# A change to a kernel

A Trainium2 kernel in raw Bass. Each change is traced through the code before it is run; then its result is given, and at the end why.

## The inputs

From the reference program:

~~~python
D_MODEL = 1024
BATCH = 1
SEQ = 512
DEPTH = 2
HEAD_DIM = 64
ROT_DIM = HEAD_DIM // 4
ROPE_THETA = 500000.0
A_HEADS = (D_MODEL // 2) // (2 * HEAD_DIM)
B_HEADS = (D_MODEL // 2) // HEAD_DIM
KV_LORA = D_MODEL // 4
IDX_HEADS = 4
IDX_DIM = 64
TOPK_MAX = 256
QBLOCK = 128
C_WIDTH = D_MODEL // 2
CONV_W = 3
POOL_WINDOWS = (2, 4, 8, 16)
POOL_WIDTH = D_MODEL // 2
POOL_GROUP = POOL_WIDTH // len(POOL_WINDOWS)
MEM_LEN = 256
X_HEADS = 4
X_HEAD_DIM = D_MODEL // 8
D_FF = 4 * D_MODEL
EPS = 1e-6
N_EVEN = (DEPTH + 1) // 2
N_ODD = DEPTH // 2
EVEN_SPLITS = (A_HEADS * 2 * HEAD_DIM, A_HEADS * 2 * HEAD_DIM, A_HEADS * 2 * HEAD_DIM,
               B_HEADS * HEAD_DIM, KV_LORA, IDX_HEADS * IDX_DIM, IDX_DIM, IDX_HEADS)
EVEN_IN = sum(EVEN_SPLITS)
ODD_SPLITS = (C_WIDTH, C_WIDTH, C_WIDTH, POOL_WIDTH)
ODD_IN = sum(ODD_SPLITS)
DEPTH_2 = 1
MIX_WIDTH = D_MODEL
MLSTM_WIDTH = MIX_WIDTH // 2
ATTN_WIDTH = MIX_WIDTH - MLSTM_WIDTH
MLSTM_HEADS = 4
MLSTM_QKV_BLOCK = 4
def setup_inputs(seed=0):
    out = dict(first_inputs(seed))
    for name, value in second_inputs(seed + 1).items():
        if name != "x":
            out[name + "_2"] = value
    return out
def setup_inputs(seed=0):
    import zlib
    import numpy as np
    out = dict(_drawn_inputs(seed))
    spreads = {}
    factors = {'g_xattn': 8.0,
     'g_mem': 5.953,
     'gq_x': 8.0,
     'gk_x': 8.0,
     'g_kv_b': 5.274,
     'gq_b': 8.0,
     'gk_b': 7.635,
     'g_kidx': 3.253,
     'pool_scale': 3.425,
     'b_ada_2': 6.75,
     'norm1_g_2': 8.0,
     'conv_b_2': 8.0,
     'b_igate_2': 171.256,
     'b_fgate_2': 3.873,
     'mlstm_norm_g_2': 64.0,
     'mlstm_skip_2': 8.0,
     'q_norm_g_2': 8.0,
     'k_norm_g_2': 8.0,
     'rel_bias_2': 8.0,
     'norm2_g_2': 8.0,
     'b_router_2': 22.88}
    for name, (base, spread) in spreads.items():
        noise = np.random.default_rng([zlib.crc32(name.encode()), seed]).standard_normal(out[name].shape)
        drawn = base * np.exp(spread * noise) if base else spread * noise
        out[name] = jnp.asarray(drawn.astype(out[name].dtype))
    for name, factor in factors.items():
        out[name] = (out[name] * factor).astype(out[name].dtype)
    return out
~~~

## The kernel

This version passes the check below. Parts that the changes do not touch are left out, as marked.

~~~python
from contextlib import ExitStack
import numpy as np
import concourse.bass as bass
from concourse import mybir
F32 = mybir.dt.float32
I32 = mybir.dt.int32
ACT = mybir.ActivationFunctionType
ALU = mybir.AluOpType
AX = mybir.AxisListType
P = 128
SEQ = 512
NT = SEQ // P
D = 1024
# ... lines 14 to 23 left out
FE = 2048
# ... lines 25 to 28 left out
    def up(self):
        self.g.totals[self.name] += 1
        return self.sem
    def at(self, n):
        return self.sem, self.base + n
# ... lines 34 to 51 left out
        self.psum = ctx.enter_context(nc.psum_tensor("banks", [P, 8, BANK], F32))
# ... lines 53 to 56 left out
    def counter(self, name):
        return Counter(self, name)
# ... lines 59 to 136 left out
def add_and_turn(g, act, gain, arrived):
# ... lines 138 to 144 left out
    added, turned, moved_v, moved_a = (g.counter(s) for s in ("x_added", "x_turned", "x_moved_v", "x_moved_a"))
    with ExitStack() as ctx:
# ... lines 147 to 152 left out
        def _(pe):
            def turn(t):
                pe.wait_ge(*added.at(NT + t + 1))
                if t >= 2:
                    pe.wait_ge(*moved_v.at(t - 1))
                    pe.wait_ge(*moved_a.at(t - 1))
                for k in range(KD):
                    mm = nc.tensor.transpose(g.psum[:, 2 * (t % 2) + k // 4, (k % 4) * P:(k % 4) * P + P],
                                             g.x[:, t, k * P:k * P + P], g.ident[:])
                mm.then_inc(turned.up(), 1)
# ... lines 163 to 177 left out
        def _(dve):
            def move(t):
                dve.wait_ge(*turned.at(t + 1))
                for half in range(2 if t == NT - 1 else 1):
                    ins = nc.vector.tensor_tensor(g.hT[:, 4 * half:4 * half + 4, t * P:t * P + P],
                                                  g.psum[:, 2 * (t % 2) + half, :].rearrange("p (k s) -> p k s", k=4),
                                                  gain[:, 4 * half:4 * half + 4].unsqueeze(2).to_broadcast([P, 4, P]),
                                                  ALU.mult)
                ins.then_inc(moved_v.up(), 1)
# ... lines 187 to 195 left out
        def _(act_eng):
# ... lines 197 to 200 left out
            def move(t):
                act_eng.wait_ge(*turned.at(t + 1))
                for k in range(4, KD):
                    ins = nc.scalar.activation(g.hT[:, k, t * P:t * P + P],
                                               g.psum[:, 2 * (t % 2) + 1, (k - 4) * P:(k - 4) * P + P], ACT.Copy,
                                               scale=gain[:, k:k + 1])
                ins.then_inc(moved_a.up(), 1)
# ... lines 208 to 227 left out
        self.summed, self.mixed, self.early_done, self.late_done, self.added = (g.counter("fold_" + n) for n in (
            "summed", "mixed", "early", "late", "added"))
# ... lines 230 to 241 left out
        bank = self.g.psum[:, self.BANK_OF[name], :]
# ... lines 243 to 303 left out
    def add(self, dve, p, names, scale=None):
# ... lines 305 to 325 left out
def fold_and_turn(g, act, gain, per, entry, scale=None, order=None):
    nc = g.nc
    turned, moved_v, moved_a = (g.counter(s) for s in ("x_turned", "x_moved_v", "x_moved_a"))
    at = g.taken
    with ExitStack() as ctx:
# ... lines 331 to 337 left out
        def _(pe):
            def turn(t, half, bank):
                pe.wait_ge(*fold.ready(t))
                for k in range(4):
                    mm = nc.tensor.transpose(g.psum[:, bank, k * P:k * P + P],
                                             g.x[:, t, (4 * half + k) * P:(4 * half + k + 1) * P], g.ident[:])
                mm.then_inc(turned.up(), 1)
            def unit(n):
                if n:
                    pe.wait_ge(*moved_a.at(n))
# ... lines 348 to 360 left out
            pe.wait_ge(*moved_a.at(4))
# ... lines 362 to 367 left out
        def _(dve):
            def move(t, bank):
                dve.wait_ge(*turned.at(2 * t + 1))
                nc.vector.tensor_tensor(g.hT[:, 0:4, t * P:t * P + P],
                                        g.psum[:, bank, :].rearrange("p (k s) -> p k s", k=4),
                                        gain[:, 0:4].unsqueeze(2).to_broadcast([P, 4, P]),
                                        ALU.mult).then_inc(moved_v.up(), 1)
# ... lines 375 to 394 left out
        def _(act_eng):
# ... lines 396 to 399 left out
            def move(t, half, bank):
                act_eng.wait_ge(*turned.at(2 * t + half + 1))
                for k in range(4):
                    ka = 4 * half + k
                    ins = nc.scalar.activation(g.hT[:, ka, t * P:t * P + P], g.psum[:, bank, k * P:k * P + P],
                                               ACT.Copy, scale=gain[:, ka:ka + 1])
                ins.then_inc(moved_a.up(), 1)
# ... lines 407 to 414 left out
def attend_steps(g, name, steps, probs, keyed, scale, lag, entry, rows=None, beside=None):
    nc = g.nc
    S, B = len(steps), 4
    ops = []
    for s, step in enumerate(steps):
        if step["opens"]:
            ops.append([])
        ops[-1].append(s)
# ... lines 423 to 425 left out
    s_scores, s_peak, s_probs, s_mixed, s_turned, s_out, s_read, s_copied_a, s_copied_v = (g.counter(n) for n in (
        "scores", "peak", "probs", "mixed", "turned", "out", "out_read", "moved_a", "moved_v"))
    s_joined, s_squared, s_scaled, s_rows_turned = (g.counter(n) for n in ("joined", "squared", "scaled", "x_turned"))
    s_rows_a, s_rows_v = g.counter("rows_moved_a"), g.counter("rows_moved_v")
    by_dve = [st["apart"] and s % 2 for s, st in enumerate(steps)]
    def wait_copied(eng, s, e):
        n = sum(by_dve[:s + 1])
        if e and by_dve[s]:
# ... lines 434 to 439 stand in the diff
        at = 0 if step["apart"] else (s - ops[op_of[s]][0]) * P
        return (keyed[op_of[s] % 2][:, e, 0:n, at:at + P],
                g.psum[:, 4 + e, 0:step["nk"]].rearrange("p (j q) -> p j q", q=P))
    with ExitStack() as ctx:
# ... lines 444 to 455 left out
        def _(pe):
            def scores(s):
# ... lines 458 to 464 left out
            def turn(s):
                step = steps[s]
                if step["apart"]:
                    pe.wait_ge(*s_probs.at(s + 1))
                else:
                    pe.wait_ge(*s_mixed.at(mixed_before[s]))
                for e in range(2):
                    if s:
                        wait_copied(pe, s - 1, e)
                    for j in range(step["nk"] // P):
                        mm = nc.tensor.transpose(g.psum[:, 4 + e, j * P:j * P + P], probs[:, s % B, e, j * P:j * P + P],
                                                 g.ident[:])
                    mm.then_inc(s_turned.up(), 1)
            def values(v):
                step = steps[ops[v][-1]]
                if beside and v == 1:
                    pe.wait_ge(*beside["moved"])
# ... lines 482 to 496 left out
                            mm = nc.tensor.matmul(g.psum[64 * e:64 * e + 64, 6 + v % 2, a:2 * P], step["v"][e][j],
                                                  held[:, e, j, a:2 * P], start=(j == 0), stop=(j == n - 1))
# ... lines 499 to 510 stand in the diff
                    pe.wait_ge(*s_peak.at(S))
                    pe.wait_ge(*s_scaled.at(NT))
                    for c in range(4):
                        for i in range(NT):
                            mm = nc.tensor.transpose(g.psum[:, c, i * P:i * P + P], rows["x"][:, i, c * P:c * P + P],
                                                     g.ident[:])
                        mm.then_inc(s_rows_turned.up(), 1)
        @block.vector
        def _(dve):
            v_ = nc.vector
            def peak(s):
                step = steps[s]
# ... lines 523 to 528 stand in the diff
                    ins = v_.tensor_tensor_reduce(probs[:, s % B, e, 0:step["nk"]],
                                                  g.psum[:, (s % 2) * 2 + e, 0:step["nk"]], step["bias"][e], -scale,
                                                  -NEG * 10, ALU.add, ALU.min, st[:, s % 8, 1, e:e + 1])
                ins.then_inc(s_peak.up(), 1)
            def mix(s):
# ... lines 534 to 541 left out
                ins.then_inc(s_mixed.up(), 1)
# ... lines 543 to 547 left out
            def finish(v):
                step = steps[ops[v][-1]]
                ps = g.psum[:, 6 + v % 2, :]
                if not step["apart"]:
                    dve.wait_ge(*s_out.at(v + 1))
                    v_.tensor_copy(step["out"], ps[:, 0:2 * P]).then_inc(s_read.up(), 1)
                    return
                r = st[:, v % 8, 3, :]
                dve.wait_ge(*s_probs.at(v + 1))
                g.vlink(v_.reciprocal(r, st[:, v % 8, 2, :]))
                g.vlink(v_.tensor_tensor(r, r, signs, ALU.mult))
                dve.wait_ge(*s_out.at(v + 1))
                g.vlink(v_.tensor_scalar(step["out"], ps[:, 0:P], r[:, 0:1], None, ALU.mult))
                v_.scalar_tensor_tensor(step["out"], ps[:, P:2 * P], r[:, 1:2], step["out"], ALU.mult,
                                        ALU.add).then_inc(s_read.up(), 1)
# ... lines 563 to 574 left out
            if rows:
                v_.memset(signs[:, 0:1], 1.0)
                v_.tensor_copy(signs[:, 1:2], g.neg_lam[:])
                g.vlink(v_.scalar_tensor_tensor(gains[:, 0:P], g.ident[:], rows["factor"], rows["gain"], ALU.mult,
                                                ALU.mult))
                v_.tensor_reduce(gain_col, gains[:, 0:P], AX.X, ALU.add).then_inc(s_joined.up(), 1)
# ... lines 581 to 588 stand in the diff
                    finish(last_of[s - lag - 2])
                if rows:
                    if s == apart + lag + 3:
# ... lines 592 to 598 left out
        def _(act):
# ... lines 600 to 607 left out
            def copy_turned(s, e):
# ... lines 609 to 611 left out
                if beside and s == ops[1][0] and e == 0:
                    act.wait_ge(*beside["free"])
                o, i = into(s, e)
                nc.scalar.activation(o, i, ACT.Copy).then_inc(s_copied_a.up(), 1)
            def square(v):
                act.wait_ge(*s_read.at(v + 1))
                if v:
                    act.wait_ge(*s_squared.at(v))
                h, i = divmod(v, NT)
                nc.scalar.activation(gains[:, 0:P], steps[v]["out"], ACT.Square,
# ... lines 622 to 636 stand in the diff
                for c in (0, 1):
                    act.wait_ge(*s_rows_turned.at(c + 1))
                    nc.scalar.activation(rows["out"][:, c, :], g.psum[:, c, :], ACT.Copy, scale=gain_col).then_inc(
                        s_rows_a.up(), 1)
        if beside:
            @block.gpsimd
            def _(pool):
                beside["pool"](pool)
COLS = dict(g_mix=0, g_xattn=16, g_mem=32, g_mlp=48, conv_w=64, pool_scale=76, conv_w_2=80, conv_b_2=100, norm1_g_2=104,
            norm2_g_2=112, mlstm_norm_g_2=120, mlstm_skip_2=124, q_norm_g_2=128, k_norm_g_2=129)
COL_SPLIT, COL_ROWS = 104, 130
ROW_GAINS = (("gq_a", 64), ("gk_a", 64), ("gq_b", 64), ("gk_b", 64), ("g_kidx", 64), ("g_sub_a", 128), ("g_kv_b", 256),
             ("gq_x", 256), ("gk_x", 256))
COL_VECTORS = tuple(COLS)
# ... lines 651 to 655 left out
    g.hT = g.sb("hT", [P, KD, SEQ])
    g.ident = g.sb("ident", [P, P])
    g.causal = g.sb("causal", [P, SEQ])
    g.zero = g.sb("zero", [P, 1])
    g.cols = g.sb("cols", [P, COL_ROWS])
# ... lines 661 to 663 left out
    g.row_stats = g.sb("row_stats", [P, 5, NT])
# ... lines 665 to 667 left out
    at = 0
# ... lines 669 to 673 left out
def opening(g, keys, kw, cq, spare):
# ... lines 675 to 685 left out
    made, zeroed, reduced, expo, dist_done, dist_added, cols_turned = (g.counter(n) for n in (
        "made", "zeroed", "reduced", "expo", "dist_done", "dist_added", "cols_turned"))
    turned, mem_squared, x_squared, krow_v, krow_a, key_squared, keyed = (g.counter(n) for n in (
        "turned", "mem_squared", "x_squared", "krow_v", "krow_a", "key_squared", "keyed"))
    scaled, x_scaled = g.counter("mem_scaled"), g.counter("x_scaled")
    free = {"v": g.counter("free_v"), "a": g.counter("free_a")}
    g.opening_free, g.row_stored, g.made = free, dist_written, made
# ... lines 693 to 703 left out
    moved = [u for u, un in enumerate(units) if un[0] not in ("kv", "in")]
# ... lines 705 to 709 left out
    with ExitStack() as ctx:
# ... lines 711 to 714 left out
        ang, turns, rest = (g.sb(n, [P, NT, 8], ctx=ctx) for n in ("angle", "turns", "rest"))
# ... lines 716 to 721 left out
        both = g.sb("key_gains", [P, 2, P], ctx=ctx)
# ... lines 723 to 728 left out
        def scale(kind, j):
# ... lines 730 to 821 left out
        def _(dve):
            v = nc.vector
            def evacuate(u):
                kind, i, j = units[u]
                wait_source(dve, u)
                src = source(u)
# ... lines 828 to 907 left out
        def _(act):
            def evacuate(u):
                kind, i, j = units[u]
                wait_source(act, u)
                src = source(u)
# ... lines 913 to 993 left out
    q_moved, squared, summed, sums_read, scored, peaked = (g.counter(n) for n in (
        "q_moved", "squared", "summed", "sums_read", "scored", "peaked"))
    exped, normed, turned, moved_v, moved_a, valued, y_moved = (g.counter(n) for n in (
        "exped", "normed", "turned", "moved_v", "moved_a", "valued", "y_moved"))
# ... lines 998 to 1038 left out
            def turn(h):
                if h:
                    pe.wait_ge(*moved_v.at(h))
                    pe.wait_ge(*moved_a.at(h))
                for i in range(NT):
                    pe.wait_ge(*normed.at(NT * h + i + 1))
                    for j in range(2):
                        mm = nc.tensor.transpose(g.psum[:, 4 + j, i * P:i * P + P],
                                                 probs[:, h % 2, i, j * P:j * P + P], g.ident[:])
                mm.then_inc(turned.up(), 1)
# ... lines 1049 to 1106 left out
            def move(h):
                dve.wait_ge(*turned.at(h + 1))
                if h >= 2:
                    dve.wait_ge(*valued.at(h - 1))
                nc.vector.tensor_copy(pT[:, h % 2, 0, :], g.psum[:, 4, :]).then_inc(moved_v.up(), 1)
# ... lines 1112 to 1146 left out
            def move(h):
                act.wait_ge(*turned.at(h + 1))
                if h >= 2:
                    act.wait_ge(*valued.at(h - 1))
                nc.scalar.activation(pT[:, h % 2, 1, :], g.psum[:, 5, :], ACT.Copy).then_inc(moved_a.up(), 1)
# ... lines 1152 to 1171 left out
def up_folded(g, u, t1, t2, t4, beside=None):
# ... lines 1173 to 1181 left out
    tokens, mixed, early_done, late_done, copied = (g.counter("fold_" + s) for s in (
        "summed", "mixed", "early", "late", "added"))
# ... lines 1184 to 1191 left out
    def part(b, r, a):
        return u[:, 4 * b + 2 * r:4 * b + 2 * r + 2, a * half:a * half + half]
# ... lines 1194 to 1344 left out
    return dict(pe=down_pe, dve=down_dve, built=built.at(6 * n))
# ... lines 1346 to 1356 left out
def index_select(g, dve, relued, read, wi, bias, scratch, small, topk=P):
# ... lines 1358 to 1382 left out
    tt, ts, stt = nc.vector.tensor_tensor, nc.vector.tensor_scalar, nc.vector.scalar_tensor_tensor
    step(lambda i: tt(isc[i], isc[i], g.causal[:, (NT - 1 - i) * P:SEQ], ALU.add))
    for r8 in range(topk // 8):
        src = work if r8 else isc
# ... lines 1387 to 1422 left out
    free = {e: g.counter("ei_free_" + e) for e in "va"}
# ... lines 1424 to 1429 left out
    turns = {"iT": [(ckT[:, k, :], [cq[:, i, k * P:k * P + P] for i in range(NT)]) for k in range(2)] +
                   [(qiT[:, k, :], [cq[:, i, 256 + k * P:256 + k * P + P] for i in range(NT)]) for k in range(2)] +
                   [(kiT[:], [ki2[:, i, :] for i in range(NT)])]}
# ... lines 1433 to 1482 left out
        def turn(name):
            for c, (out, _) in enumerate(turns[name]):
                if who[where[name, c]] == "v":
                    wait_done(dve, (name, c))
                    v.tensor_copy(out, g.psum[:, where[name, c] % 8, :]).then_inc(free["v"].up(), 1)
# ... lines 1488 to 1575 left out
        bias = g.sb("e_bias", [P, 1152], ctx=ctx)
# ... lines 1577 to 1619 left out
def odd_mixer(g):
# ... lines 1621 to 1630 left out
    tokens, mixed, early_done, late_done, copied = (g.counter("fold_" + s) for s in (
        "summed", "mixed", "early", "late", "added"))
    fold_v, fold_a, fold_squares = g.counter("x_moved_v").total(), g.counter("x_moved_a").total(), g.act_n
    opened, built, scaled, convolved, written, joined = (g.counter(s) for s in (
        "x_added", "x_turned", "x_moved_v", "probs", "freed_a", "joined"))
# ... lines 1636 to 1640 left out
    with ExitStack() as ctx:
        yT = g.sb("o_yT", [P, KD, SEQ], ctx=ctx)
        with ExitStack() as c2:
# ... lines 1644 to 1656 left out
            def part(b, r, a):
                return into[b][:, 2 * r:2 * r + 2, a * half:a * half + half]
# ... lines 1659 to 1856 left out
            def _(act):
# ... lines 1858 to 1867 left out
                for m in range(NT):
                    act.wait_ge(*mixed_pool.at(m + 1))
                    at = COLS["pool_scale"] + m
                    nc.scalar.activation(yT[:, 4 + m, :], g.psum[:, pool_banks[m], :], ACT.Copy,
                                         scale=g.cols[:, at:at + 1]).then_inc(written.up(), 1)
# ... lines 1873 to 1902 left out
def joined(inputs):
    def row(names):
        return np.concatenate([np.asarray(inputs[n], np.float32).reshape(-1) for n in names])
    cols = [np.asarray(inputs[n], np.float32).reshape(-1) for n in COL_VECTORS]
    cols = np.concatenate([np.tile(c, 2) if c.size < P else c for c in cols]).reshape(COL_ROWS, P)
    return {"col_vectors": cols,
            "row_vectors": row([n for n, _ in ROW_GAINS])[None], "lambda_vectors": row(LAMBDAS)[None]}
def modulation_parts(g, arena, mod):
# ... lines 1911 to 1913 left out
    silued, added = g.counter("c_silu"), g.counter("mod_added")
# ... lines 1915 to 1918 left out
    rows = t["w_ada_2"][0].rearrange("(k p) n -> p k n", p=P)
# ... lines 1920 to 1950 left out
def second_inputs(g, u, mod, aq, head_sums, square, diag, st, sums, turned_parts, entry):
# ... lines 1952 to 1959 left out
    columns, columns_read, columns_summed, gates, gates_v, gates_a = (g.counter(n) for n in (
# ... lines 1961 to 1963 left out
    squared, scaled, turned, moved_v, moved_a, aq_squared, aq_read, aq_moved = (g.counter(n) for n in (
        "squared", "scaled", "turned", "moved_v", "moved_a", "aq_squared", "aq_read", "aq_moved"))
    parts = (0, 1, 3, 4)
    rows = [(2, 0), (2, 1), (5, 0), (5, 1)]
# ... lines 1968 to 1976 left out
    def _(pe):
# ... lines 1978 to 1989 left out
        def turn(t, half, bank):
            pe.wait_ge(*scaled.at(t + 1))
            for k in range(4):
                ka = 4 * half + k
                mm = nc.tensor.matmul(g.psum[:, bank, k * P:k * P + P], g.x[:, t, ka * P:ka * P + P], diag[:, t, :],
                                      start=True, stop=True)
            mm.then_inc(turned.up(), 1)
# ... lines 1997 to 2037 left out
    def _(dve):
        v = nc.vector
        def norm(t):
# ... lines 2041 to 2044 left out
            for i in (t, t + 1):
                v.tensor_scalar(diag[:, i, :], g.ident[:], rstd[:, i:i + 1], None, ALU.mult).then_inc(scaled.up(), 1)
        def move(t, bank):
            dve.wait_ge(*turned.at(2 * t + 1))
            for k in range(4):
                ins = v.tensor_scalar(g.hT[:, k, t * P:t * P + P], g.psum[:, bank, k * P:k * P + P],
                                      g.modc[:, 1, k:k + 1], g.modc[:, 0, k:k + 1], ALU.mult, ALU.add)
            ins.then_inc(moved_v.up(), 1)
# ... lines 2053 to 2072 left out
        for i in (0, 2):
            dve.wait_ge(*gates.at(i + 1))
# ... lines 2075 to 2103 left out
    def _(act):
        for i in (1, 3):
            act.wait_ge(*gates.at(i + 1))
            nc.scalar.activation(row(i), g.psum[:, 3 + i, :], ACT.Copy).then_inc(gates_a.up(), 1)
        def squares(t):
# ... lines 2109 to 2111 left out
            nc.scalar.activation(square, g.x[:, t, :], ACT.Square, accum_out=total[:, t:t + 1]).then_inc(
                squared.up(), 1)
        def move(t, half, bank):
            act.wait_ge(*turned.at(2 * t + half + 1))
            for k in range(4):
                ka = 4 * half + k
                ins = nc.scalar.activation(g.hT[:, ka, t * P:t * P + P], g.psum[:, bank, k * P:k * P + P],
                                           ACT.Identity, bias=g.modc[:, 0, ka:ka + 1], scale=g.modc[:, 1, ka:ka + 1])
            ins.then_inc(moved_a.up(), 1)
# ... lines 2121 to 2131 left out
        for m in range(NT):
# ... lines 2133 to 2135 left out
            nc.scalar.activation(square[:, (m % 2) * BANK:(m % 2) * BANK + BANK], g.psum[:, 3 + m, :],
                                 ACT.Square).then_inc(aq_squared.up(), 1)
            nc.scalar.activation(aq[:, m, :], g.psum[:, 3 + m, :], ACT.Copy).then_inc(aq_moved.up(), 1)
    return aq_moved
def mixed_inputs(g, arena, part, oT, xcT, aq, ak, av, qkT, hr, head_sums, bias, bias_landed, aq_moved):
    nc, t = g.nc, g.t
    down_done = g.tiles - NT
    xmT, w1, vx = part(10240, 4, SEQ), part(12288, NT, SEQ), part(14336, NT, 4, P + 1)
# ... lines 2144 to 2155 stand in the diff
    qT, kT = qkT[:, 0:4, :], qkT[:, 4:8, :]
    w = [xmT, w1]
    scan = [(h, d) for h in range(4) for d in range(2)]
    N = len(scan)
    first = g.taken
    base = {}
    for name in ("xm", "o", "ak", "av"):
        base[name] = g.tiles
        g.tiles += NT
        g.done_at.append(g.tiles)
    g.taken = first + 4
    group = {n: first + i for i, n in enumerate(("xm", "o", "ak", "av"))}
    gates_landed, blocks_landed = g.sem("gates_landed"), g.sem("blocks_landed")
    zeroed, packed, gated, logf, lned, scanned, gates_turned, gates_moved, built = (g.counter(n) for n in (
        "zeroed", "packed", "gated", "logf", "lned", "scanned", "gates_turned", "gates_moved", "built"))
    xm_moved, summed, silued, made, q_moved, k_moved, v_moved, o_moved, skipped = (g.counter(n) for n in (
        "xm_moved", "summed", "silued", "made", "q_moved", "k_moved", "v_moved", "o_moved", "skipped"))
    s_s, s_m, s_diff, s_exp, s_w, s_mask, s_num, s_fin, filled, f_squared, f_read, h_squared, h_read = (
# ... lines 2174 to 2179 stand in the diff
        return g.psum[:, 5:7, :].rearrange("p b (t c) -> p b t c", t=2)[:, :, :, c0:c1]
    block = g.block
    @block.sync
    def _(sp):
# ... lines 2184 to 2188 left out
        with nc.allow_non_contiguous_dma(reason="four biases of four bytes each"):
            for i, (name, d) in enumerate((("b_igate_2", 0), ("b_igate_2", 1), ("b_fgate_2", 0), ("b_fgate_2", 1))):
                sp.dma_start(gate_bias[32 * i:32 * i + 4, :],
# ... lines 2192 to 2201 stand in the diff
        for i in range(3):
            for h in range(4):
                o = w_diag[:, i, h].rearrange("p (b j) -> p b j", j=4)
                src = w_blk[:, i, h].unsqueeze(1).to_broadcast([P, 32, 4])
                g.plink(nc.gpsimd.affine_select(out=o, in_=src, compare_op=ALU.is_ge, fill=0.0, base=0,
# ... lines 2207 to 2209 left out
        for s in range(4 * N):
# ... lines 2211 to 2217 left out
    def _(pe):
# ... lines 2219 to 2227 left out
        def blocks(h):
            for what in range(3):
# ... lines 2230 to 2242 left out
                mm.then_inc(made.up(), 1)
        def numerator(n):
            h, d = scan[n]
            pe.wait_ge(*s_mask.at(4 * n + 4))
            if n >= 1:
                pe.wait_ge(*s_fin.at(n))
            for tt in range(NT):
                js = range(0, tt + 1) if d == 0 else range(tt, NT)
                o = numbers(0, P + 1)[:, tt // 2, tt % 2, :]
                for j in js:
                    mm = nc.tensor.matmul(o, w[n % 2][:, j, tt * P:tt * P + P], vx[:, j, h, :], start=(j == js[0]),
                                          stop=(j == js[-1]))
            mm.then_inc(s_num.up(), 1)
# ... lines 2256 to 2264 left out
        mm.then_inc(gated.up(), 1)
# ... lines 2266 to 2283 left out
        pe.wait_ge(*o_moved.at(1))
        across("o", ws, 3, 5)
        for n, (h, d) in enumerate(scan):
# ... lines 2287 to 2308 left out
            else:
                pe.wait_ge(*o_moved.at(3))
# ... lines 2311 to 2314 left out
            if n == 1:
                pe.wait_ge(*o_moved.at(4))
            if n:
                numerator(n - 1)
        def turn(i):
            x, c = turns[i]
            if x is hr:
                pe.wait_ge(*h_scaled.at(c + 1))
            if i == 0:
                pe.wait_ge(*filled.at(N))
            elif i == 1:
# ... lines 2326 to 2341 stand in the diff
        q_gain, k_gain = (g.cols[:, COLS[n]:COLS[n] + 1] for n in ("q_norm_g_2", "k_norm_g_2"))
        v.tensor_tensor(gain, q_gain, k_gain, ALU.mult).then_inc(gain_made.up(), 1)
        g.vlink(v.memset(wp, 0.0))
# ... lines 2345 to 2350 left out
        for m in range(4):
            x, c = xmT[:, m, :], xcT[:, m, :]
            taps = [g.cols[:, COLS["conv_w_2"] + 4 * j + m:COLS["conv_w_2"] + 4 * j + m + 1] for j in range(5)]
# ... lines 2354 to 2361 left out
            ins.then_inc(summed.up(), 1)
        dve.wait_ge(*gated.at(1))
# ... lines 2364 to 2384 left out
        for h in range(4):
            u = 3 * h + 1
            dve.wait_ge(*made.at(u + 1))
# ... lines 2388 to 2390 left out
        at = g.psum[:, 4, 0:256].rearrange("p (t d x) -> p t d x", d=2, x=32)[:, :, :, 0:4]
# ... lines 2392 to 2402 left out
        def weigh(s):
# ... lines 2404 to 2408 left out
            if n >= 2:
                dve.wait_ge(*s_num.at(n - 1))
            v.tensor_tensor(w[n % 2][:, j, p:z], e[:, s % 2, p:z], g.psum[:, j, p:z], ALU.mult).then_inc(s_w.up(), 1)
        def finish(n):
            h, d = scan[n]
            dve.wait_ge(*s_num.at(n + 1))
            sums = numbers(P, P + 1)[:, :, :, 0]
            low, inv = (den[:, i, :].rearrange("p (b t) -> p b t", b=2) for i in range(2))
            en = enT[:, :, d, h].rearrange("p (b t) -> p b t", b=2)
            g.vlink(v.scalar_tensor_tensor(low, sums, -1.0, en, ALU.mult, ALU.max))
            g.vlink(v.tensor_tensor(low, sums, low, ALU.max))
            g.vlink(v.reciprocal(inv, low))
            if d == 0:
                o = hr[:, :, h * P:h * P + P].rearrange("p (b t) c -> p b t c", b=2)
                ins = v.tensor_tensor(o, numbers(0, P), inv.unsqueeze(3).to_broadcast([P, 2, 2, P]), ALU.mult)
            else:
                for tt in range(NT):
                    o = hr[:, tt, h * P:h * P + P]
                    ins = v.scalar_tensor_tensor(o, numbers(0, P)[:, tt // 2, tt % 2, :], den[:, 1, tt:tt + 1], o,
                                                 ALU.mult, ALU.add)
            ins.then_inc(s_fin.up(), 1)
            dve.wait_ge(*s_fin.at(n + 1))
        def head_scale(h):
            dve.wait_ge(*h_squared.at(h + 1))
            v.tensor_reduce(hst[:, 0, :], hr_square, AX.X, ALU.add).then_inc(h_read.up(), 1)
            dve.wait_ge(*h_read.at(h + 1))
            g.vlink(v.tensor_scalar(hst[:, 1, :], hst[:, 0, :], ROOT / P, ROOT * EPS, ALU.mult, ALU.add))
            rsqrt(g, hst[:, 2, :], hst[:, 1, :], hst[:, 3, :])
            o = hr[:, :, h * P:h * P + P]
            v.tensor_tensor(o, o, hst[:, 2, :].unsqueeze(2).to_broadcast([P, NT, P]), ALU.mult).then_inc(
                h_scaled.up(), 1)
        for s in range(4 * N + 1):
# ... lines 2441 to 2447 left out
            if s % 4 == 0 and s >= 8:
                finish(s // 4 - 2)
# ... lines 2450 to 2455 left out
                dve.wait_ge(*f_read.at(NT))
                scales()
            if s == 4 * 6 + 1:
# ... lines 2459 to 2466 stand in the diff
            act.wait_ge(g.tiles_done, base["xm"] + m + 1)
            nc.scalar.activation(xmT[:, m, :], g.psum[:, m, :], ACT.Copy).then_inc(xm_moved.up(), 1)
        def silu(m):
            act.wait_ge(*summed.at(m + 1))
            b = COLS["conv_b_2"] + m
            nc.scalar.activation(xcT[:, m, :], xcT[:, m, :], ACT.Silu, bias=g.cols[:, b:b + 1]).then_inc(
                silued.up(), 1)
        def take_blocks(h):
            u = 3 * h
            act.wait_ge(*made.at(u + 1))
            nc.scalar.activation(qT[:, h, :], g.psum[:, u % 4, :], ACT.Copy).then_inc(q_moved.up(), 1)
            act.wait_ge(*made.at(u + 3))
            nc.scalar.activation(vx[:, :, h, 0:P], g.psum[:, (u + 2) % 4, :].rearrange("p (t e) -> p t e", e=P),
                                 ACT.Copy).then_inc(v_moved.up(), 1)
        def take_o(m, bank):
            act.wait_ge(g.tiles_done, base["o"] + m + 1)
            nc.scalar.activation(oT[:, m, :], g.psum[:, bank, :], ACT.Sigmoid).then_inc(o_moved.up(), 1)
# ... lines 2484 to 2492 left out
        g.alink(nc.scalar.activation(eg, eg, ACT.Exp, scale=-1.0))
        nc.scalar.activation(eg, eg, ACT.Ln, bias=1.0).then_inc(lned.up(), 1)
# ... lines 2495 to 2506 left out
        act.wait_ge(*made.at(12))
        for m in range(4):
            c = COLS["mlstm_skip_2"] + m
            nc.scalar.activation(xcT[:, m, :], xcT[:, m, :], ACT.Copy, scale=g.cols[:, c:c + 1]).then_inc(
                skipped.up(), 1)
        act.wait_ge(*scanned.at(1))
        for n, (h, d) in enumerate(scan):
            for s in range(4 * n, 4 * n + 4):
                p, z = span(d, s % 4)
                act.wait_ge(*s_diff.at(s + 1))
                nc.scalar.activation(e[:, s % 2, p:z], e[:, s % 2, p:z], ACT.Exp, scale=-1.0).then_inc(s_exp.up(), 1)
            if n % 2 and n > 2:
                act.wait_ge(*s_fin.at(n - 1))
                if n > 3:
                    act.wait_ge(*h_read.at(n // 2 - 1))
                nc.scalar.activation(hr_square, hr[:, :, (n // 2 - 1) * P:(n // 2) * P], ACT.Square).then_inc(
# ... lines 2523 to 2525 left out
            if name == "ak":
                if m:
                    act.wait_ge(*f_read.at(m))
                nc.scalar.activation(ak_square, g.psum[:, 7, :], ACT.Square).then_inc(f_squared.up(), 1)
            elif m == 0:
                act.wait_ge(*f_read.at(NT))
            nc.scalar.activation((ak if name == "ak" else av)[:, m, :], g.psum[:, 7, :], ACT.Copy).then_inc(
                filled.up(), 1)
        def move(i):
            x, c = turns[i]
            act.wait_ge(*turned.at(i + 1))
            if x is aq:
                ins = nc.scalar.activation(qkT[:, c, :], g.psum[:, banks[i], :], ACT.Copy)
            elif x is ak:
                ins = nc.scalar.activation(qkT[:, 4 + c, :], g.psum[:, banks[i], :], ACT.Copy, scale=gain)
            else:
                n = COLS["mlstm_norm_g_2"] + c
# ... lines 2543 to 2581 stand in the diff
    first = g.taken
    base = g.tiles
    g.tiles += 2 * NT
# ... lines 2585 to 2589 left out
    x_turned, x_moved, logits_done, constant_done, weights_scaled, scaled, peaked, exponents, shares, shares_turned = (
        g.counter(n) for n in ("x_turned", "x_moved_a", "scored", "made", "weighted", "scaled",
                               "peak", "probs", "normed", "headed"))
    numbered, cut, cut_turned, marked, summed, ranked = (g.counter(n) for n in (
        "num", "exped", "rooted", "masked", "summed", "counted"))
# ... lines 2595 to 2599 left out
    at = [3 * D]
# ... lines 2601 to 2608 left out
    marks, ranks, before, total, logits = take(NT, 2, E), take(NT, 2, E), take(NT - 1, 2, E), take(E), take(NT, E)
    bias, sums, share = take(NT), take(NT), take(NT)
# ... lines 2611 to 2630 left out
    def tensor(pe):
# ... lines 2632 to 2650 left out
        def turn_shares(m):
            pe.wait_ge(*shares.at(m + 1))
            nc.tensor.transpose(g.psum[0:E, 7, m * P:m * P + P], aff[:, m, :], g.ident[:]).then_inc(
# ... lines 2654 to 2677 left out
        for u in range(2 * NT):
# ... lines 2679 to 2681 left out
            for k in range(KD):
                between(u, k)
                if u == 0 and k < HALF:
                    pe.wait_ge(*late["rows_gated"].at(k + 1))
# ... lines 2686 to 2731 left out
    def vector(dve):
        v = nc.vector
        def add_unit(u):
            m, b = u // 2, u % 2
            dve.wait_ge(g.tiles_done, base + u + 1)
            cols = slice(b * BANK, b * BANK + BANK)
# ... lines 2738 to 2823 left out
def experts(g, late, mod, gate2, out):
# ... lines 2825 to 2835 left out
    rows = out[0].rearrange("(t p) d -> p t d", p=P)
# ... lines 2837 to 2839 left out
    earlier = [(g0 + (s - g0) % RING) // RING for s in range(RING)] + [0] * RING
# ... lines 2841 to 2855 left out
        at = {}
# ... lines 2857 to 2888 left out
    xc, sg, y, h2, hot, gated, slot, aff, pos = (late[n] for n in ("xc", "sg", "y", "h2", "hot", "gated", "slot", "aff",
                                                                   "pos"))
    hT = mod[:, 0:FE].rearrange("p (f s) -> p f s", s=P)
# ... lines 2892 to 2927 left out
        for c, (at, n) in enumerate(cuts):
# ... lines 2929 to 2933 left out
    def _(pe):
# ... lines 2935 to 2944 left out
        def pair_of_groups(part, i, j, bank, lhs, start, stop, gathered=False):
# ... lines 2946 to 2982 left out
        def turn(i, b):
            pe.wait_ge(s_hid.sem, i * nf + (s_hid.base + b + 1))
            if b >= 2:
                pe.wait_ge(s_copy.sem, i * nf + (s_copy.base + b - 1))
            for c in range(4):
                mm = nc.tensor.transpose(g.psum[:, 4 + b % 2, c * P:c * P + P], hid[:, b % 2, c * P:c * P + P],
                                         g.ident[:])
            mm.then_inc(s_turn.up(), 1)
# ... lines 2991 to 3004 left out
        def scatter(i, u):
            if u >= 2:
                pe.wait_ge(s_add.sem, i * 2 * NT + (s_add.base + u - 1 - 2 * NT))
            tt, c = u // 2, u % 2
# ... lines 3009 to 3085 left out
    def _(act):
# ... lines 3087 to 3105 left out
        at, n = cuts[2]
        for tt in range(0, NT, 2):
            act.wait_ge(s_add.sem, (pairs - 1) * 2 * NT + (s_add.base + 2 * NT + tt + 1))
            act.dma_start(rows[:, tt, at:at + n], g.x[:, tt, at:at + n]).then_inc(written, 16)
    @block.vector
    def _(dve):
# ... lines 3112 to 3125 left out
        def add(i, u):
            tt, c = u // 2, u % 2
# ... lines 3128 to 3131 left out
        def last_add(c):
            at, n = cuts[c]
            for tt in range(NT):
                dve.wait_ge(s_back.sem, (pairs - 1) * 2 * NT + (s_back.base + c * NT + tt + 1))
                xs = g.x[:, tt, at:at + n]
                nc.vector.tensor_tensor(xs, g.psum[:, last_banks[c][tt], 0:n], xs, ALU.add).then_inc(
# ... lines 3138 to 3190 left out
def second_block(g, out):
# ... lines 3192 to 3196 left out
    with ExitStack() as ctx:
        arena = g.sb("second_arena", [P, ARENA], ctx=ctx)[:]
        def part(at, *shape):
            n = int(np.prod(shape))
            names = " ".join("abcd"[:len(shape)])
            return arena[:, at:at + n].rearrange(f"p ({names}) -> p {names}", **dict(zip("abcd", shape)))
# ... lines 3203 to 3205 left out
        aq = part(18100, NT, BANK)
        head_sums = g.sb("s_head_stats", [P, 4, 32], ctx=ctx)
        aq_moved = second_inputs(g, u, mod, aq, head_sums, part(16384, D), part(17408, NT, P), part(17920, 4, NT),
                                 part(18100, 2, 4, 2, P), part(17936, 160), entry)
        av, qkT, ak, hr = part(0, NT, BANK), part(2048, KD, SEQ), part(6144, NT, BANK), part(8192, NT, BANK)
        oT, xcT = (mod[:, a * D:(a + 2) * D].rearrange("p (h s) -> p h s", h=4) for a in (0, 3))
        bias = part(10240, 8, 896)
        bias_landed = [g.sem(f"distance_bias_landed_{i}") for i in range(3)]
# ... lines 3214 to 3220 stand in the diff
                      v=[[av[:, j, (2 * p + e) * 64:(2 * p + e) * 64 + 64] for j in range(NT)] for e in range(2)],
# ... lines 3222 to 3230 stand in the diff
        stats = head_sums.rearrange("p a b -> p (a b)")
        late = dict(two_slots=arena[:, 0:8192], slots=[arena[:, i * 4096:(i + 1) * 4096] for i in range(3)] + [flat(g.hT)], h2=part(12288, NT, D),
                    xT=part(16384, 12, P), y=arena[:, 16384:16384 + D], xc=part(17408, KD, P),
                    slot=arena[:, 18432:18432 + CAP], hot=part(18496, NT, P), gated=part(19008, NT, P),
                    sg=arena[:, 19520:19520 + SEQ], aff=stats[:, 0:NT * EXPERTS].rearrange("p (t e) -> p t e", t=NT),
                    pos=stats[:, NT * EXPERTS:2 * NT * EXPERTS].rearrange("p (t e) -> p t e", t=NT),
                    rows_gated=memory_rows["gated"], read=g.counter("out_read").total(), out=g.counter("out").total())
# ... lines 3238 to 3254 left out
def halves(w):
    l, rows, cols = w.shape
    w = w.reshape(l, 2, rows // (4 * P), 2, P, cols)
    return np.ascontiguousarray(w.transpose(0, 2, 4, 1, 3, 5)).reshape(l, rows // (4 * P), P, 4 * cols)
def packed(w, narrow=False):
    _, e, rows, cols = w.shape
# ... lines 3261 to 3291 left out
~~~

## The check

Each version is built for the chip and then run in the instruction-level simulator with its race detector on. The run must end, and the outputs must be finite and agree with the reference within bounds. A version can fail by a data race, a semaphore race, a deadlock, NaN or inf, wrong values, a read of memory that it has not written, or a refusal by the build. The simulator fills memory that was never written with NaN and refuses most reads of bytes that still belong to an earlier tile.

## Change 1, to the kernel above

~~~diff
--- before.py
+++ after.py
@@ -434,6 +434,8 @@
             eng.wait_ge(*s_copied_v.at(n))
         else:
             eng.wait_ge(*s_copied_a.at(2 * s + e + 1 - sum(by_dve[:s])))
+    if beside:
+        beside["follow"](s_mixed)
     def into(s, e):
         step = steps[s]
         n = step["nk"] // P
@@ -499,12 +501,16 @@
                 mm.then_inc(s_out.up(), 1)
             entry(pe)
             for s in range(S + lag + 1):
+                if beside and s == 1:
+                    beside["free_banks"](pe)
                 if s < S:
                     scores(s)
-                if beside and s == 1:
-                    beside["pe"](pe)
+                if beside and s < 2:
+                    beside["pe"][s](pe)
                 if 0 <= s - lag < S:
                     turn(s - lag)
+                if beside and s == 2:
+                    beside["pe"][s](pe)
                 if s - lag - 1 in last_of:
                     values(last_of[s - lag - 1])
                 if rows and s == S:
@@ -523,6 +529,8 @@
                 dve.wait_ge(*s_scores.at(s + 1))
                 if s >= B:
                     dve.wait_ge(*s_turned.at(2 * (s - B) + 2))
+                if beside and s == 2:
+                    dve.wait_ge(*beside["turned"])
                 for e in range(2):
                     if "ready" in step:
                         dve.wait_ge(*step["ready"][e])
@@ -581,8 +589,12 @@
             for s in range(S + lag + 2):
                 if s < S:
                     peak(s)
+                if beside and s == 0:
+                    beside["dve"][0]()
                 if 1 <= s <= S:
                     mix(s - 1)
+                if beside and s == 1:
+                    beside["dve"][1]()
                 if 0 <= s - lag < S and by_dve[s - lag]:
                     copy_turned(s - lag)
                 if s - lag - 2 in last_of:
@@ -622,15 +634,17 @@
                                      accum_out=total[:, 4 * i + h:4 * i + h + 1]).then_inc(s_squared.up(), 1)
             if rows:
                 act.wait_ge(*s_joined.at(1))
-            if beside:
-                beside["act"](act)
             for s in range(S + lag):
                 if s >= lag:
                     copy_turned(s - lag, 0)
                     if not by_dve[s - lag]:
                         copy_turned(s - lag, 1)
+                if beside and s == 2:
+                    beside["act"][2](act)
                 if s < S:
                     exponent(s)
+                if beside and s < 2:
+                    beside["act"][s](act)
                 if rows and 0 <= s - lag - 3 < apart:
                     square(s - lag - 3)
             if rows:
@@ -2144,12 +2158,12 @@
     e = part(16400, 2, SEQ)
     mrow = arena[0:64, 17424:17424 + SEQ]
     aT, enT = part(17936, NT, 2, 4), part(17968, NT, 2, 4)
-    den, hst = part(18000, 2, NT), part(18008, 4, NT)
+    den, hst = part(18000, 2, NT), g.row_stats
     w_diag, w_blk = part(12288, 3, 4, P), part(13824, 3, 4, 4)
     wp, gw, pre, gate_bias = part(6144, KD, P), part(7168, KD, 16), part(7296, SEQ), part(7808, 1)
     gain = part(18030, 1)
-    turns = [(x, c) for c in range(4) for x in (aq, ak)] + [(hr, c) for c in range(3)]
-    banks = [7, 4, 0, 1, 2, 3, 7, 4, 0, 1, 2]
+    turns = [(x, c) for c in range(4) for x in (aq, ak)] + [(hr, c) for c in range(4)]
+    banks = [7, 4, 0, 1, 2, 3, 7, 4, 7, 6, 7, 7]
     f, eg, cum, a = (arena[0:64, i * SEQ:i * SEQ + SEQ] for i in range(4))
     nm = arena[0:64, 8192:8192 + SEQ]
     ak_square, hr_square = part(0, SEQ), g.causal[:].rearrange("p (t d) -> p t d", t=NT)
@@ -2174,6 +2188,7 @@
         g.counter(n) for n in ("scores", "mrow", "diff", "exp", "weighted", "masked", "num", "finished", "filled",
                                        "f_squared", "f_read", "h_squared", "h_read"))
     turned, moved, gain_made, h_scaled = (g.counter(n) for n in ("turned", "moved_a", "gain_made", "joined"))
+    then = {}
     def span(d, j):
         return (j * P, SEQ) if d == 0 else (0, (j + 1) * P)
     def numbers(c0, c1):
@@ -2192,10 +2207,11 @@
                              t[name][0, d].rearrange("(h o) -> h o", o=1)).then_inc(gates_landed, 16)
         g.prefetch(sp, g.taken)
         sp.wait_ge(g.copied, 16)
-        sp.wait_ge(*s_num.at(N))
         for h in range(8):
+            if h in (0, 2):
+                sp.wait_ge(*s_num.at(N - 1 if h == 0 else N))
             src = bass.AP(g.distances.tensor, g.distances[h].offset + 127, [[1023, P], [1, 896]])
-            sp.dma_start(bias[:, h, :], src).then_inc(bias_landed[min((h + 2) // 3, 2)], 16)
+            sp.dma_start(bias[:, h, :], src).then_inc(bias_landed[min(h // 2, 2)], 16)
     @block.gpsimd
     def _(pool):
         pool.wait_ge(blocks_landed, 48)
@@ -2326,16 +2342,23 @@
                 pe.wait_ge(*s_diff.at(4 * N))
             elif i < 6:
                 pe.wait_ge(*s_w.at(4 * N - 5 + i))
+            elif banks[i] == 6:
+                pe.wait_ge(*s_fin.at(N))
             else:
-                pe.wait_ge(*moved.at(i - 5))
+                pe.wait_ge(*moved.at(max(j for j in range(i) if banks[j] == banks[i]) + 1))
             for tt in range(NT):
                 mm = nc.tensor.transpose(g.psum[:, banks[i], tt * P:tt * P + P], x[:, tt, c * P:c * P + P], g.ident[:])
             mm.then_inc(turned.up(), 1)
-        for i in range(3):
+        for i in range(8):
             turn(i)
-        numerator(N - 1)
-        for i in range(3, len(turns)):
-            turn(i)
+        def last_numerator(pe):
+            numerator(N - 1)
+        def three_rows(pe):
+            for i in range(8, 11):
+                turn(i)
+        def last_row(pe):
+            turn(11)
+        then["pe"] = (last_numerator, three_rows, last_row)
     @block.vector
     def _(dve):
         v = nc.vector
@@ -2459,8 +2482,7 @@
                 scale_rows(ak)
             if s % 8 == 7 and s > 8:
                 head_scale(s // 8 - 1)
-        finish(N - 1)
-        head_scale(3)
+        then["dve"] = (lambda: finish(N - 1), lambda: head_scale(3))
     @block.scalar
     def _(act):
         def take_xm(m):
@@ -2543,39 +2565,36 @@
                 ins = nc.scalar.activation(g.hT[:, c, :], g.psum[:, banks[i], :], ACT.Copy, scale=g.cols[:, n:n + 1])
             ins.then_inc(moved.up(), 1)
         act.wait_ge(*gain_made.at(1))
-        for i in range(5):
+        for i in range(8):
             move(i)
-        act.wait_ge(*s_fin.at(N))
-        act.wait_ge(*h_read.at(3))
-        nc.scalar.activation(hr_square, hr[:, :, 3 * P:4 * P], ACT.Square).then_inc(h_squared.up(), 1)
-        for i in range(5, len(turns)):
-            move(i)
-    return dict(turns=moved.at(len(turns)), skipped=skipped.at(4), gates=o_moved.at(4), scaled=h_scaled.at(4),
-                finished=s_fin.at(N))
-def last_head(g, hr, xcT, oT, before):
+        def two_rows(act):
+            move(8)
+            act.wait_ge(*s_fin.at(N))
+            act.wait_ge(*h_read.at(3))
+            nc.scalar.activation(hr_square, hr[:, :, 3 * P:4 * P], ACT.Square).then_inc(h_squared.up(), 1)
+            move(9)
+        then["act"] = (two_rows, lambda act: move(10), lambda act: move(11))
+    return dict(then, rows=[moved.at(9 + h) for h in range(4)], scores=(moved.at(4), moved.at(6)),
+                skipped=skipped.at(4), gates=o_moved.at(4), turned=turned.at(len(turns)), moved=moved.at(len(turns)))
+def gated_heads(g, xcT, oT, before):
     nc = g.nc
-    turned, moved, added, gated = (g.counter(n) for n in ("made", "skipped", "summed", "rows_gated"))
-    def on_tensor(pe):
-        pe.wait_ge(*before["scaled"])
-        for tt in range(NT):
-            mm = nc.tensor.transpose(g.psum[:, 7, tt * P:tt * P + P], hr[:, tt, 3 * P:4 * P], g.ident[:])
-        mm.then_inc(turned.up(), 1)
-    def on_scalar(act):
-        c = COLS["mlstm_norm_g_2"] + 3
-        act.wait_ge(*turned.at(1))
-        nc.scalar.activation(g.hT[:, 3, :], g.psum[:, 7, :], ACT.Copy, scale=g.cols[:, c:c + 1]).then_inc(moved.up(), 1)
+    added, gated = (g.counter(n) for n in ("summed", "rows_gated"))
+    mixed = []
+    def follow(counter):
+        mixed.append(counter)
     def on_pool(pool):
-        pool.wait_ge(*before["turns"])
         pool.wait_ge(*before["skipped"])
         pool.wait_ge(*before["gates"])
+        pool.wait_ge(*mixed[0].at(1))
         for h in range(4):
-            if h == 3:
-                pool.wait_ge(*moved.at(1))
+            pool.wait_ge(*before["rows"][h])
             nc.gpsimd.tensor_tensor(g.hT[:, h, :], g.hT[:, h, :], xcT[:, h, :], ALU.add).then_inc(added.up(), 1)
         for h in range(4):
             pool.wait_ge(*added.at(h + 1))
+            pool.wait_ge(*mixed[0].at(6 + h))
             nc.gpsimd.tensor_tensor(g.hT[:, h, :], g.hT[:, h, :], oT[:, h, :], ALU.mult).then_inc(gated.up(), 1)
-    return dict(pe=on_tensor, act=on_scalar, pool=on_pool, moved=moved.at(1), free=added.at(4), gated=gated)
+    return dict(before, follow=follow, free_banks=lambda pe: pe.wait_ge(*before["scores"][1]), pool=on_pool,
+                free=added.at(4), gated=gated)
 def close_parts(g, late, mod):
     nc, t = g.nc, g.t
     E, HALF = EXPERTS, KD // 2
@@ -3214,7 +3233,7 @@
         moved = mixed_inputs(g, arena, part, oT, xcT, aq, ak, av, qkT, hr, head_sums, bias, bias_landed, aq_moved)
         QT, KT = qkT[:, 0:4, :], qkT[:, 4:8, :]
         def landed(h):
-            return bias_landed[min((h + 2) // 3, 2)], (16, 48, 64)[min((h + 2) // 3, 2)]
+            return bias_landed[min(h // 2, 2)], (32, 32, 64)[min(h // 2, 2)]
         steps = [dict(apart=False, opens=i % 2 == 0, nk=SEQ, q=[QT[64 * e:64 * e + 64, p, i * P:i * P + P] for e in range(2)],
                       k=[KT[64 * e:64 * e + 64, p, :] for e in range(2)],
                       bias=[bias[:, 2 * p + e, 384 - P * i:896 - P * i] for e in range(2)],
@@ -3222,9 +3241,8 @@
                       out=g.hT[:, 4 + p, (i - 1) * P:(i + 1) * P], ready=[landed(2 * p + e) for e in range(2)],
                       **{"from": [0] * NT}) for p in range(4) for i in range(NT)]
         def turns_moved(pe):
-            pe.wait_ge(*moved["turns"])
-            pe.wait_ge(*moved["finished"])
-        memory_rows = last_head(g, hr, xcT, oT, moved)
+            pe.wait_ge(*moved["scores"][0])
+        memory_rows = gated_heads(g, xcT, oT, moved)
         attend_steps(g, "s_att", steps, part(6144, 4, 2, BANK),
                      [a.rearrange("p (e j q) -> p e j q", e=2, j=4) for a in
                       (part(17920, 2048), mod[:, 3 * D:5 * D])], 0.125, 2, turns_moved, beside=memory_rows)
~~~

### Trace

1. The hunks, in order.
- `attend_steps`: adds `beside["follow"](s_mixed)`. PE gets `free_banks` at s=1, `pe[0]` and `pe[1]` after `scores`, and `pe[2]` after `turn(0)`.
- DVE: `peak(2)` waits `beside["turned"]`; `dve[0]` follows `peak(0)` and `dve[1]` follows `mix(0)`.
- ACT: `act[0]` and `act[1]` follow `exponent(s)`; `act[2]` follows the copies at s=2.
- `mixed_inputs`: `hst` moves to `g.row_stats`; there are 12 turns on banks `[7,4,0,1,2,3,7,4,7,6,7,7]`.
- sync: bias heads 0 and 1 wait `s_num.at(N-1)`, the rest `s_num.at(N)`; the landing groups are now 2, 2 and 4 heads.
- PE, DVE and ACT tails of `mixed_inputs` are deferred through `then`.
- `last_head` becomes `gated_heads`; `landed` and `turns_moved` follow.

2. Bias loads. `bias` starts at 10240 with 896 words per head, so heads 0 and 1 cover 10240 to 12032. `xmT` is 10240 to 12288 and serves as `w[0]`, used by even n. `s_num.at(7)` covers numerator 6, the last even one. Head 2 starts at 12032 and runs into `w1` (12288), which numerator 7 reads; it waits `s_num.at(8)`. The semaphores reach 32, 32 and 64, exactly what `landed` gives. Closed.

3. Does the early attention start deadlock over numerator 7? `peak(0)` needs heads 0 and 1, which need only numerator 6. PE issues `scores(0)`, then numerator 7, which needs `s_mask.at(32)` and `s_fin.at(7)`. `finish(6)` runs at s=32 inside `range(4 * N + 1)`. DVE runs `finish(7)` after `peak(0)`. No cycle there.

4. PSUM banks, taking each counter at its intended meaning. `scores(0)` uses banks 0 and 1, last held by turns 2 and 3: `moved.at(4)`. `scores(1)` uses 2 and 3, turns 4 and 5: `moved.at(6)` in `free_banks`. Turn 8 on bank 7 waits `moved.at(7)`, turn 9 on bank 6 waits `s_fin.at(8)`, turn 10 waits `moved.at(9)`, turn 11 waits `moved.at(11)`. `values(0)` on bank 6 follows turn 11's wait, which covers move 9. The design is sound if each number names the intended increment.

5. Buffers. `probs` is 6144 to 10240, with 1024 words per slot. Slots 0 and 1 lie on `ak`, whose turns (the last is turn 7) PE issues before `scores(0)`; the Trainium skill's TensorE page states that matmuls complete in program order, so `s_scores` covers them. Slot 2 is 8192 to 9216, on `hr` (8192 to 10240). `peak(2)` therefore needs turn 11 to have finished, which is the purpose of `dve.wait_ge(*beside["turned"])`. `hst` needs four rows of NT and `row_stats` has five. Its other users at this point are in left-out lines.

6. Do the deferred increments keep their numbers? `up` does `self.g.totals[self.name] += 1` and `at` returns `self.base + n`. The constructor is left out, but `g.counter("x_moved_v").total()` and `g.counter("out_read").total()` read, through a fresh counter, what earlier code of the same name issued. Totals thus belong to the name, and a new counter must start from them, since the semaphore is shared by name. `mixed_inputs` makes `turned` and `moved` as `"turned"` and `"moved_a"`. `attend_steps` makes `s_turned` and `s_copied_a` as `"turned"` and `"moved_a"` too. The names collide.

7. Before the change all of `mixed_inputs`' increments were issued before `attend_steps` built its counters, and the closures handed over used other names (`"made"`, `"skipped"`, `"summed"`). Now only eight turns and eight moves are issued by then. Let B be the base of `turned` in `mixed_inputs`. `s_turned.base` is B+8, so `s_turned.at(1)` is B+9.

8. Actual PE increments of the semaphore from there on:
- s=1, `three_rows`: turns 8, 9 and 10 give B+9, B+10, B+11.
- s=2, attention `turn(0)`: e=0 gives B+12, e=1 gives B+13.
- s=2, `last_row`: turn 11 gives B+14.

9. ACT at s=2 runs `copy_turned(0, 0)`. Its own wait is in left-out lines, but its read is `g.psum[:, 4 + e, 0:step["nk"]]`, whose producer is `mm.then_inc(s_turned.up(), 1)`; the wait for step 0, e=0 would be `s_turned.at(1)`, B+9. Turn 8 alone meets that. ACT already passed B+11 for `move(10)`, so nothing holds the read of bank 4 until the attention transposes write it. PE still has to wait for `s_mixed` before those. The copy and the write are unordered.

10. A case with every wait printed: `beside["turned"]` is `turned.at(12)`, B+12. By step 8 that value arrives with the e=0 transposes of attention `turn(0)`, two increments before turn 11. `peak(2)` may then write `probs[:, 2, ...]` at 8192 to 9216 while turn 11 still has to read `hr[:, tt, 3 * P:4 * P]` for tt 0 and 1, in the same words. `scores(2)` precedes `turn(0)` on PE and does not cover turn 11. This is a data race on SBUF. It is independent of the left-out wait in step 9.

11. ACT `move(11)` waits `turned.at(12)`, also B+12, and reads bank 7, while turn 11 writes bank 7 and posts only B+14. That is a second fully printed race, a PE write against an ACT read of one bank. The skill's PSUM page says such an overlap raises a collision and mostly returns wrong data.

12. `moved_a`: with M as base, `s_copied_a.base` is M+8. ACT posts moves 8, 9 and 10 as M+9 to M+11, the two copies of step 0 as M+12 and M+13, and move 11 as M+14. `before["moved"]`, M+12, is met by the first copy, so pool's `rows[3]` can let the add on `g.hT[:, 3, :]` run before move 11 writes it. A third race.

13. Could this be a hang or a semaphore race instead? Every collision makes a count arrive earlier than intended, never later, so `wait_ge` still passes. All `turned` increments come from PE and all these `moved_a` increments from ACT, each in one fixed order, so a given value is met by one definite increment. The fault is missing data ordering. `s_joined` shares `"joined"` with `h_scaled`, but its waits stand under `if rows`, which is off in this call.

14. Forecast: bias loads, landing counts, bank plan and dependency cycle close. The counters do not. The first fault met is around s=2: ACT copying bank 4 before `turn(0)`, then `move(11)` on bank 7 and `peak(2)` over `hr`. The missing order holds on every schedule, so the race detector should report a data race before any value is compared.

Verdict before the run: it fails with a data race (chance of passing: 5 in 100).

### Result

The version failed with a data race.

~~~text
PsumBankConflict: PSUM bank conflict (core 0): PE WRITE(banks) and the earlier Activation READ(banks) both use PSUM bank 4, partitions 0-31, and nothing orders them: the earlier instruction is Activation instruction #727 and engine PE is only synchronized with Activation instructions through #721.
Prior Instruction I-10794 : ACT Activation wait:S[turned]>=105 out=[dt.float32@second_arena_set+17920:[[20148, 128], [256, 4], [1, 128]]] in=[dt.float32@banks_set+2048:[[4096, 128], [1, 512]], 0, 1, 0] func=ActivationFunctionType.Copy  update:S[moved_a]++1
Current Instruction I-10246 :  PE Matmult wait:S[mixed]>=21 out=[dt.float32@banks_set+2048:[[4096, 128], [1, 128]]] in=[dt.float32@ident_set:[[128, 128], [1, 128]], dt.float32@second_arena_set+6144:[[20148, 128], [1, 128]]] start_tensor_calc=True stop_tensor_calc=True is_transpose=True tile_size=(128, 128) tile_position=(0, 0) 
~~~

## Trying a fix

Step 9 of the trace found this fault, from the collision in steps 6 and 7. The message's Activation #727 is the bank 4 copy, waiting `S[turned]>=105` and posting `moved_a`; the PE write behind `S[mixed]>=21` is attention's transpose. Separate names also mend steps 10 to 12.

~~~diff
--- before.py
+++ after.py
@@ -2188,5 +2188,5 @@
         g.counter(n) for n in ("scores", "mrow", "diff", "exp", "weighted", "masked", "num", "finished", "filled",
                                        "f_squared", "f_read", "h_squared", "h_read"))
-    turned, moved, gain_made, h_scaled = (g.counter(n) for n in ("turned", "moved_a", "gain_made", "joined"))
+    turned, moved, gain_made, h_scaled = (g.counter(n) for n in ("x_turned", "x_moved_a", "gain_made", "joined"))
     then = {}
     def span(d, j):
~~~

`x_turned` and `x_moved_a` already exist, posted by PE and ACT in `fold_and_turn`. `attend_steps` posts `x_turned` only under `if rows`, off here, so the twelve turns and moves keep their numbers, and attention's `turned` and `moved_a` count only its own. `close_parts` likely makes its counters after the deferred posts. The remaining risks are a left-out use of either name, another user of `row_stats`, and a buffer race the first fault hid. Chance of passing: 80 in 100.

The patched version passed the check.

The pass confirms that separate names restore the missing order; it was not run on a chip. The patch cures the fault: each wait again counts its own increments, no wait is added and the deferral stays whole. `h_scaled` still shares `"joined"` with `s_joined`, harmless while `rows` is off and worth mending before a call passes both. The patch gives `turned` of `mixed_inputs` the name of `s_rows_turned`, `"x_turned"`, with the same limit. The try's remark on when `close_parts` makes its counters was a guess at left-out lines.

## Why change 1 failed

A counter's base is its name's total when the counter is made, so increments issued later under a shared name meet the later counter's waits. The rule comes from `up`, `at` and the uses of `total()`; the constructor is left out, and the message and the pass agree with it.

The shared names were safe before the change because `mixed_inputs` had issued all its increments by then, and `last_head` used other names. A chip would be harmed (not run): the copy can take stale data, and the Trainium skill's PSUM page says a same-bank overlap raises an error and mostly returns wrong data.

The trace in hindsight. The forecast of a data race was right. Steps 6 to 9 decided it and hold: they name the pair in the message.

Step 6 inferred the base from the left-out constructor, and step 9 inferred the copy's wait; `S[turned]>=105` and `S[moved_a]++1` fit both. The further races of steps 10 to 12 were not reported; the renaming removes them too. The patched version keeps the bias loads, bank plan and deferral, so its pass settles in the simulator the doubts of steps 2 to 5, including the left-out users of `g.row_stats`.

To carry over. When a change defers a function's increments past the point where a later function makes its counters, compare the counter names of both: if totals go by name, a shared name lets the deferred increments meet the later function's waits, and the later function's increments meet the waits on the deferred ones.
